# Routed-expert phase: two-buffer weight streaming for the first 16 expert pairs, with the per-layer-embedding gate units spread over those pairs

A Trainium2 kernel in raw Bass, reviewed for correctness before it was run.

## The reference

~~~python
import functools
import jax
import jax.numpy as jnp
from jax import lax
import numpy as np
D_MODEL = 1024
BATCH = 1
SEQ = 512
DEPTH = 1
DEC_BATCH = 8
DEC_SEQ = 8
PAST_LEN = 1024
PAGE_SIZE = 128
N_HEADS = 16
N_KV_HEADS = 2
HEAD_DIM = 64
GROUP = N_HEADS // N_KV_HEADS
WINDOW = 128
ATTN_BLOCK = WINDOW
Q_W = N_HEADS * HEAD_DIM
KV_W = N_KV_HEADS * HEAD_DIM
CONV_DIM = D_MODEL
CONV_WIDTH = 3
IN_SPLITS = (
    Q_W,
    Q_W + KV_W,
    Q_W + 2 * KV_W,
    Q_W + 2 * KV_W + CONV_DIM,
    Q_W + 2 * KV_W + 2 * CONV_DIM,
    Q_W + 2 * KV_W + 3 * CONV_DIM,
    Q_W + 2 * KV_W + 3 * CONV_DIM + D_MODEL,
)
IN_COLS = Q_W + 2 * KV_W + 3 * CONV_DIM + 2 * D_MODEL
N_EXPERTS = 64
TOP_K = 6
N_GROUPS = 8
TOPK_GROUPS = 4
EXPERT_FF = 256
SHARED_FF = 256
ROUTED_SCALE = 2.5
MOE_BLOCK = 128
PLE_DIM = 256
LN_EPS = 1e-5
DN_ALPHA = (2 * DEPTH) ** 0.25
DN_BETA = (8 * DEPTH) ** -0.25
kernel_name = "hybrid_swa_sink_shortconv_moe_deepnorm_step"
def layer_norm(x, g, b):
    xf = x.astype(jnp.float32)
    mu = jnp.mean(xf, axis=-1, keepdims=True)
    xc = xf - mu
    var = jnp.mean(xc * xc, axis=-1, keepdims=True)
    return (xc * lax.rsqrt(var + LN_EPS) * g + b).astype(x.dtype)
def sink_softmax(logits, valid, sinks):
    s = sinks.astype(jnp.float32).reshape(N_KV_HEADS, GROUP)[:, :, None, None]
    logits = jnp.where(valid, logits, -jnp.inf)
    m = jnp.maximum(jnp.max(logits, axis=-1, keepdims=True), s)
    e = jnp.where(valid, jnp.exp(logits - m), 0.0)
    return e / (jnp.sum(e, axis=-1, keepdims=True) + jnp.exp(s - m))
def swa_prompt(q, k, v, sinks):
    n, s = q.shape[:2]
    nb = s // ATTN_BLOCK
    qb = q.reshape(n, nb, ATTN_BLOCK, N_KV_HEADS, GROUP, HEAD_DIM)
    kb = k.reshape(n, nb, ATTN_BLOCK, N_KV_HEADS, HEAD_DIM)
    vb = v.reshape(n, nb, ATTN_BLOCK, N_KV_HEADS, HEAD_DIM)
    def with_prev(t):
        prev = jnp.concatenate([jnp.zeros_like(t[:, :1]), t[:, :-1]], axis=1)
        return jnp.concatenate([prev, t], axis=2)
    kk, vv = with_prev(kb), with_prev(vb)
    logits = jnp.einsum('nbqkgd,nbskd->nbkgqs', qb, kk,
                        preferred_element_type=jnp.float32) * (HEAD_DIM ** -0.5)
    qpos = jnp.arange(ATTN_BLOCK)[:, None] + ATTN_BLOCK
    kpos = jnp.arange(2 * ATTN_BLOCK)[None, :]
    rel = qpos - kpos
    band = (rel >= 0) & (rel < WINDOW)
    real = (jnp.arange(nb)[:, None] > 0) | (kpos >= ATTN_BLOCK)
    valid = (band[None] & real[:, None, :])[None, :, None, None]
    p = sink_softmax(logits, valid, sinks).astype(v.dtype)
    out = jnp.einsum('nbkgqs,nbskd->nbqkgd', p, vv).reshape(n, s, Q_W)
    wc = min(WINDOW, s)
    return out, k[:, s - wc:], v[:, s - wc:]
def swa_sample(q, k, v, sinks, cache_k, cache_v):
    n, s = q.shape[:2]
    wc = cache_k.shape[1]
    kk = jnp.concatenate([cache_k, k], axis=1)
    vv = jnp.concatenate([cache_v, v], axis=1)
    qg = q.reshape(n, s, N_KV_HEADS, GROUP, HEAD_DIM)
    logits = jnp.einsum('nqkgd,nskd->nkgqs', qg, kk,
                        preferred_element_type=jnp.float32) * (HEAD_DIM ** -0.5)
    rel = jnp.arange(s)[:, None] - (jnp.arange(wc + s)[None, :] - wc)
    valid = (rel >= 0) & (rel < WINDOW)
    p = sink_softmax(logits, valid, sinks).astype(v.dtype)
    out = jnp.einsum('nkgqs,nskd->nqkgd', p, vv).reshape(n, s, Q_W)
    return out, kk[:, s:], vv[:, s:]
def short_conv(u, prev, w):
    s = u.shape[1]
    full = jnp.concatenate([prev, u], axis=1)
    y = full[:, 0:s] * w[0]
    for j in range(1, CONV_WIDTH):
        y = y + full[:, j:j + s] * w[j]
    return y, full[:, s:]
def swiglu(x, wg, wu, wd):
    return (jax.nn.silu(x @ wg) * (x @ wu)) @ wd
def route(x2, w_router, router_bias):
    t = x2.shape[0]
    scores = jax.nn.sigmoid((x2 @ w_router).astype(jnp.float32))
    biased = scores + router_bias.astype(jnp.float32)
    grp = biased.reshape(t, N_GROUPS, N_EXPERTS // N_GROUPS)
    grp_score = jnp.sum(lax.top_k(grp, 2)[0], axis=-1)
    _, gidx = lax.top_k(grp_score, TOPK_GROUPS)
    gmask = jnp.sum(jax.nn.one_hot(gidx, N_GROUPS), axis=1) > 0
    emask = jnp.repeat(gmask, N_EXPERTS // N_GROUPS, axis=1)
    _, eidx = lax.top_k(jnp.where(emask, biased, -jnp.inf), TOP_K)
    gw = jnp.take_along_axis(scores, eidx, axis=-1)
    gw = gw / jnp.sum(gw, axis=-1, keepdims=True) * ROUTED_SCALE
    return eidx, gw
def routed_experts(x2, eidx, gw, w_e_gate, w_e_up, w_e_down):
    t, d = x2.shape
    a = t * TOP_K
    flat_e = eidx.reshape(-1)
    flat_tok = jnp.arange(a, dtype=jnp.int32) // TOP_K
    flat_w = gw.reshape(-1)
    order = jnp.argsort(flat_e)
    sorted_e = flat_e[order]
    counts = jnp.bincount(flat_e, length=N_EXPERTS)
    starts = jnp.cumsum(counts) - counts
    padded = (counts + MOE_BLOCK - 1) // MOE_BLOCK * MOE_BLOCK
    pad_end = jnp.cumsum(padded)
    pad_start = pad_end - padded
    dest = pad_start[sorted_e] + jnp.arange(a) - starts[sorted_e]
    n_blocks = -(-(a + N_EXPERTS * (MOE_BLOCK - 1)) // MOE_BLOCK)
    rows = n_blocks * MOE_BLOCK
    row_tok = jnp.full((rows,), t, jnp.int32).at[dest].set(flat_tok[order])
    row_w = jnp.zeros((rows,), jnp.float32).at[dest].set(flat_w[order])
    block_e = jnp.minimum(
        jnp.searchsorted(pad_end, jnp.arange(n_blocks) * MOE_BLOCK, side='right'),
        N_EXPERTS - 1)
    x_pad = jnp.concatenate([x2, jnp.zeros((1, d), x2.dtype)], axis=0)
    xb = x_pad[row_tok].reshape(n_blocks, MOE_BLOCK, d)
    def expert_block(args):
        xblk, e = args
        return swiglu(xblk, w_e_gate[e], w_e_up[e], w_e_down[e])
    yb = lax.map(expert_block, (xb, block_e)).reshape(rows, d)
    y = jax.ops.segment_sum(yb * row_w[:, None].astype(yb.dtype), row_tok, num_segments=t + 1)
    return y[:t].astype(x2.dtype)
def decoder_layer(h, p, attn_fn, conv_prev, lw):
    n, s, _ = h.shape
    z = h @ lw['w_in']
    q, k, v, c_b, c_c, c_h, g_a, g_c = jnp.split(z, IN_SPLITS, axis=-1)
    q = q.reshape(n, s, N_HEADS, HEAD_DIM)
    k = k.reshape(n, s, N_KV_HEADS, HEAD_DIM)
    v = v.reshape(n, s, N_KV_HEADS, HEAD_DIM)
    attn, new_k, new_v = attn_fn(q, k, v, lw['attn_sinks'])
    conv, new_conv = short_conv(c_c * c_h, conv_prev, lw['conv_w'])
    conv = c_b * conv
    merged = (jax.nn.sigmoid(g_a) * (attn @ lw['w_attn_out'])
              + jax.nn.sigmoid(g_c) * (conv @ lw['w_conv_out']))
    mix = merged @ lw['w_o']
    h = layer_norm(DN_ALPHA * h + mix, lw['ln1_g'], lw['ln1_b'])
    x2 = h.reshape(n * s, D_MODEL)
    eidx, gw = route(x2, lw['w_router'], lw['router_bias'])
    ffn = (swiglu(x2, lw['w_s_gate'], lw['w_s_up'], lw['w_s_down'])
           + routed_experts(x2, eidx, gw, lw['w_e_gate'], lw['w_e_up'], lw['w_e_down']))
    ple = jax.nn.sigmoid(h @ lw['w_ple_gate']) * (p @ lw['w_ple_proj'])
    h = layer_norm(DN_ALPHA * h + ffn.reshape(n, s, D_MODEL) + ple, lw['ln2_g'], lw['ln2_b'])
    return h, new_k, new_v, new_conv
def setup_inputs(seed: int = 0) -> dict:
    key = jax.random.key(seed)
    ks = jax.random.split(key, 32)
    def nrm(k, shape, scale):
        return jax.random.normal(k, shape, jnp.float32) * scale
    wc = min(WINDOW, PAST_LEN)
    return {
        'x_prompt': nrm(ks[0], (BATCH, SEQ, D_MODEL), 1.0),
        'x_sample': nrm(ks[1], (DEC_BATCH, DEC_SEQ, D_MODEL), 1.0),
        'p_prompt': nrm(ks[2], (DEPTH, BATCH, SEQ, PLE_DIM), 1.0),
        'p_sample': nrm(ks[3], (DEPTH, DEC_BATCH, DEC_SEQ, PLE_DIM), 1.0),
        'state_win_k': nrm(ks[4], (DEPTH, DEC_BATCH, wc, N_KV_HEADS, HEAD_DIM), 1.0),
        'state_win_v': nrm(ks[5], (DEPTH, DEC_BATCH, wc, N_KV_HEADS, HEAD_DIM), 1.0),
        'state_conv': nrm(ks[6], (DEPTH, DEC_BATCH, CONV_WIDTH - 1, CONV_DIM), 1.0),
        'w_in': nrm(ks[7], (DEPTH, D_MODEL, IN_COLS), D_MODEL ** -0.5),
        'attn_sinks': nrm(ks[8], (DEPTH, N_HEADS), 0.5),
        'conv_w': nrm(ks[9], (DEPTH, CONV_WIDTH, CONV_DIM), CONV_WIDTH ** -0.5),
        'w_attn_out': nrm(ks[10], (DEPTH, Q_W, D_MODEL), Q_W ** -0.5),
        'w_conv_out': nrm(ks[11], (DEPTH, CONV_DIM, D_MODEL), CONV_DIM ** -0.5),
        'w_o': nrm(ks[12], (DEPTH, D_MODEL, D_MODEL), D_MODEL ** -0.5 * DN_BETA),
        'ln1_g': 1.0 + nrm(ks[13], (DEPTH, D_MODEL), 0.01),
        'ln1_b': nrm(ks[14], (DEPTH, D_MODEL), 0.01),
        'w_router': nrm(ks[15], (DEPTH, D_MODEL, N_EXPERTS), D_MODEL ** -0.5),
        'router_bias': nrm(ks[16], (DEPTH, N_EXPERTS), 0.01),
        'w_e_gate': nrm(ks[17], (DEPTH, N_EXPERTS, D_MODEL, EXPERT_FF), D_MODEL ** -0.5),
        'w_e_up': nrm(ks[18], (DEPTH, N_EXPERTS, D_MODEL, EXPERT_FF), D_MODEL ** -0.5),
        'w_e_down': nrm(ks[19], (DEPTH, N_EXPERTS, EXPERT_FF, D_MODEL), EXPERT_FF ** -0.5 * DN_BETA),
        'w_s_gate': nrm(ks[20], (DEPTH, D_MODEL, SHARED_FF), D_MODEL ** -0.5),
        'w_s_up': nrm(ks[21], (DEPTH, D_MODEL, SHARED_FF), D_MODEL ** -0.5),
        'w_s_down': nrm(ks[22], (DEPTH, SHARED_FF, D_MODEL), SHARED_FF ** -0.5 * DN_BETA),
        'w_ple_gate': nrm(ks[23], (DEPTH, D_MODEL, D_MODEL), D_MODEL ** -0.5),
        'w_ple_proj': nrm(ks[24], (DEPTH, PLE_DIM, D_MODEL), PLE_DIM ** -0.5),
        'ln2_g': 1.0 + nrm(ks[25], (DEPTH, D_MODEL), 0.01),
        'ln2_b': nrm(ks[26], (DEPTH, D_MODEL), 0.01),
    }
def reference(x_prompt, x_sample, p_prompt, p_sample, state_win_k, state_win_v, state_conv,
              w_in, attn_sinks, conv_w, w_attn_out, w_conv_out, w_o, ln1_g, ln1_b,
              w_router, router_bias, w_e_gate, w_e_up, w_e_down, w_s_gate, w_s_up, w_s_down,
              w_ple_gate, w_ple_proj, ln2_g, ln2_b):
    hp, hs = x_prompt, x_sample
    kp_l, vp_l, cp_l, ks_l, vs_l, cs_l = [], [], [], [], [], []
    for i in range(DEPTH):
        lw = {
            'w_in': w_in[i], 'attn_sinks': attn_sinks[i], 'conv_w': conv_w[i],
            'w_attn_out': w_attn_out[i], 'w_conv_out': w_conv_out[i], 'w_o': w_o[i],
            'ln1_g': ln1_g[i], 'ln1_b': ln1_b[i], 'w_router': w_router[i],
            'router_bias': router_bias[i], 'w_e_gate': w_e_gate[i], 'w_e_up': w_e_up[i],
            'w_e_down': w_e_down[i], 'w_s_gate': w_s_gate[i], 'w_s_up': w_s_up[i],
            'w_s_down': w_s_down[i], 'w_ple_gate': w_ple_gate[i], 'w_ple_proj': w_ple_proj[i],
            'ln2_g': ln2_g[i], 'ln2_b': ln2_b[i],
        }
        conv0 = jnp.zeros((hp.shape[0], CONV_WIDTH - 1, CONV_DIM), hp.dtype)
        hp, kp, vp, cp = decoder_layer(hp, p_prompt[i], swa_prompt, conv0, lw)
        attn_s = functools.partial(swa_sample, cache_k=state_win_k[i], cache_v=state_win_v[i])
        hs, ks_, vs_, cs_ = decoder_layer(hs, p_sample[i], attn_s, state_conv[i], lw)
        kp_l.append(kp); vp_l.append(vp); cp_l.append(cp)
        ks_l.append(ks_); vs_l.append(vs_); cs_l.append(cs_)
    return (hp, hs, jnp.stack(kp_l), jnp.stack(vp_l), jnp.stack(cp_l),
            jnp.stack(ks_l), jnp.stack(vs_l), jnp.stack(cs_l))
_drawn_inputs = setup_inputs
def setup_inputs(seed=0):
    import zlib
    import numpy as np
    out = dict(_drawn_inputs(seed))
    spreads = {}
    factors = {'attn_sinks': 6.903, 'ln2_g': 5.598, 'ln2_b': 5.604}
    for name, (base, spread) in spreads.items():
        noise = np.random.default_rng([zlib.crc32(name.encode()), seed]).standard_normal(out[name].shape)
        drawn = base * np.exp(spread * noise) if base else spread * noise
        out[name] = jnp.asarray(drawn.astype(out[name].dtype))
    for name, factor in factors.items():
        out[name] = (out[name] * factor).astype(out[name].dtype)
    return out
~~~

## The kernel before

This version passed the check below.

Parts that the change does not touch are left out, as marked.

~~~python
from contextlib import ExitStack
import numpy as np
import concourse.bass as bass
from concourse import mybir
F32 = mybir.dt.float32
F32R = mybir.dt.float32r
BF16 = mybir.dt.bfloat16
I32 = mybir.dt.int32
U32 = mybir.dt.uint32
ALU = mybir.AluOpType
ACT = mybir.ActivationFunctionType
AX = mybir.AxisListType
P = 128
D = 1024
KC = D // P
SEQ, NB_S, S_S = 512, 8, 8
NS = NB_S * S_S
T = SEQ + NS
HALF = T // 2
NT = (T + P - 1) // P
N_HEADS, N_KV, HD = 16, 2, 64
NPAIR_H = N_HEADS // N_KV
WIN = 128
NBLK = SEQ // WIN
KEYS_S = WIN + NS
Q_W, KV_W = N_HEADS * HD, N_KV * HD
PLE = 256
NE, TOPK, NGRP, TOPG = 64, 6, 8, 4
FF = 256
ROUTED_SCALE = 2.5
ALPHA = 2 ** 0.25
LN_EPS = 1e-5
NPE = NE // 2
SLOT = 64
MAXPASS = NPE + T * TOPK // SLOT + 4
BIG = 1e30
PAD_V = 16000.0
COL_K, COL_CB = Q_W, Q_W + 2 * KV_W
COL_CC, COL_CH = COL_CB + D, COL_CB + 2 * D
COL_GA, COL_GC = COL_CB + 3 * D, COL_CB + 4 * D
GW = 256
Q_AT, GA_AT = (1, 2, 4, 6), (3, 5, 7, 8)
G_AO, G_C, G_GC, G_WO, G_END = 9, 13, 25, 33, 37
N_STEP = NBLK * NPAIR_H
N_UNITS = NT * D // GW
NSIG = 2
BUF_OF = (0, 1, 0, 1, 0, 1, 0, 2)
RING = (1, 0, 2)
GATE_SLOT = (1, 0, 0, 0)
TPAIR = 3
LAST_ORDER = (NT - 1, *range(NT - 1))
N_ON_PE = 4
def pack_constants():
    neg = -BIG
    ident = np.eye(P, dtype=np.float32)
    q, k = np.arange(P)[:, None] + P, np.arange(2 * P)[None]
    band = (q - k >= 0) & (q - k < WIN)
    first = band & (k >= P)
    mask_p = np.where(np.stack([first, band], 1), 0.0, neg).astype(np.float32).reshape(P, -1)
    row = np.arange(P)
    s_of = row % S_S
    mask_s = np.full((P, NB_S, KEYS_S), neg, np.float32)
    for b in range(NB_S):
# ... lines 64 to 70 left out
    iota64 = np.tile(np.arange(64, dtype=np.float32), (P, 1))
    iota128 = np.tile(np.arange(128, dtype=np.float32), (P, 1))
    iota_pass = np.tile(np.arange(MAXPASS, dtype=np.float32), (P, 1))
    side = np.tile((np.arange(NE) % 2 * SLOT).astype(np.float32), (P, 1))
# ... lines 75 to 87 left out
def decoder_step(nc, x_prompt, x_sample, p_prompt, p_sample, win_k, win_v, conv_state, w_in, sinks,
# ... lines 89 to 92 left out
    with ctx:
# ... lines 94 to 96 left out
        def sem(name):
            return ctx.enter_context(nc.semaphore(name))
# ... lines 99 to 173 left out
        proj = ctx.enter_context(nc.psum_tensor("proj", [P, 4, 512], F32))
        att = ctx.enter_context(nc.psum_tensor("att", [P, 4, 512], F32))
# ... lines 176 to 198 left out
        u_done, pr_ready, cv_hi, cv_lo = sem("u_done"), sem("pr_ready"), sem("cv_hi"), sem("cv_lo")
        mg_ready, mg_hi, mg_lo = sem("mg_ready"), sem("mg_hi"), sem("mg_lo")
        cn_tr, cn_out = sem("cn_tr"), sem("cn_out")
        st_out, win_out = sem("st_out"), sem("win_out")
        o_w2, o_w1, o_w0, o_x = 20480, 69632, 118784, 167936
        res = at("res", [P, NT, D], F32, o_a)
        xt_hi = at("xt_hi", [P, KC, T], F32R, o_w2)
        xt_lo = at("xt_lo", [P, KC, T], F32R, o_w2 + 18432)
        pp_raw, pp_lo = (at(n, [P, 2, D], d, o_x) for n, d in (("pp_raw", F32), ("pp_lo", F32R)))
        pp_hi = at("pp_hi", [P, 2, D], F32R, o_x + 8192)
        g1b1 = at("g1b1", [P, 2, D], F32, o_x + 16384)
        p_tok = at("p_tok", [P, NT, PLE], F32, o_x + 26624)
        pt_hi = at("pt_hi", [P, 2, T], F32R, o_x + 31744)
        pt_lo = at("pt_lo", [P, 2, T], F32R, o_x + 36352)
        ppo = [at(f"ppo{i}", [P, NT, 512], F32, o) for i, o in enumerate((o_w1 + 32768, o_w2 + 36864))]
        sig_g = at("sig_g", [P, NSIG, GW], F32, o_w2 + 47104)
        sw_raw = [at(f"sw_raw{i}", [P, KC * FF], F32, o_w0 + 16384 * i + 8192) for i in range(3)]
        sw_lo = [at(f"sw_lo{i}", [P, KC * FF], F32R, o_w0 + 16384 * i + 8192) for i in range(3)]
        sw_hi = [at(f"sw_hi{i}", [P, KC * FF], F32R, o_w0 + 16384 * i) for i in range(3)]
        hs_f = at("hs_f", [P, 2, T], F32, o_w1 + 43008)
        hs_lo = at("hs_lo", [P, 2, T], F32R, o_w1 + 43008)
        hs_hi = at("hs_hi", [P, 2, T], F32R, o_x + 16384)
        pg_raw = [at(f"pg_raw{i}", [P, KC * GW], F32, o_x + 16384 * i) for i in range(2)]
        pg_lo = [at(f"pg_lo{i}", [P, KC * GW], F32R, o_x + 16384 * i) for i in range(2)]
        pg_hi = [at(f"pg_hi{i}", [P, KC * GW], F32R, o_x + 16384 * i + 8192) for i in range(2)]
        cc2 = at("cc2", [P, C2_W], F32, o_w1)
        rbias = at("rbias", [P, NE], F32, o_w1 + 2560)
        rw_raw, rw_lo = (at(n, [P, KC, NE], d, o_w1 + 4096) for n, d in (("rw_raw", F32), ("rw_lo", F32R)))
        rw_hi = at("rw_hi", [P, KC, NE], F32R, o_w1 + 6144)
        lt = at("lt", [NE, T], F32, o_w1 + 8192)
        tri, ones = cc2[:, 0:P], cc2[:, P:2 * P]
        iota64, iota128 = cc2[:, 2 * P:2 * P + 64], cc2[:, 2 * P + 64:3 * P + 64]
        iota_pass = cc2[:, 3 * P + 64:3 * P + 64 + MAXPASS]
        side, val = cc2[:, 3 * P + 64 + MAXPASS:3 * P + 128 + MAXPASS], cc2[:, 3 * P + 128 + MAXPASS:C2_W]
        def ppo_of(u):
            j, t = u // NT, u % NT
            return ppo[j // 2][0:ntok(t), t, j % 2 * GW:(j % 2 + 1) * GW]
        NTK = NT * TOPK
        picked = at("picked", [P, NTK, NE], F32, o_w1 + 4096)
        tab_a = at("tab_a", [P, 2, TPAIR, P], F32, o_w1 + 4096)
        tab_b = at("tab_b", [P, 2, TPAIR, 2, MAXPASS], F32, o_w1 + 4096 + 8 * TPAIR * P)
        next_routing = [o_w1 + 11776]
        def rsm(name, shape, dt):
            size = {F32: 4, I32: 4, U32: 4, BF16: 2}[dt] * int(np.prod(shape[1:]))
            t = at(name, shape, dt, next_routing[0])
            next_routing[0] += (size + 31) // 32 * 32
            return t
        scores = rsm("scores", [P, NT, NE], F32)
        biased = rsm("biased", [P, NT, NE], F32)
        slot_map = rsm("slot_map", [P, NT, NE], F32)
        rank_i = rsm("rank_i", [P, NT, NE], I32)
        col_map = rsm("col_map", [P, NT, NE], F32)
# ... lines 251 to 283 left out
        x2_d = nc.dram_tensor("x2_rows", [T, D], F32)
        rows_d = nc.dram_tensor("expert_rows", [T * 8 + 1, D], F32)
# ... lines 286 to 327 left out
        QUADS = [(t, c) for t in range(NT) for c in range(2)]
        def at_step(n):
            return n // 8, n % 8 // 2, n // 8 * 2 + n % 2
        def ntok(t):
            return P if t < NT - 1 else NS
        def two(ap):
# ... lines 334 to 340 left out
        def split_hi(act, g, used=None, count=None):
# ... lines 342 to 350 left out
            else:
                nc.scalar.activation(w_hi[:, g.par, :], w_raw[:, g.par, :], ACT.Copy).then_inc(hi_done, 1)
        def split_lo(dve, g):
            dve.wait_ge(hi_done, g.v + 1)
# ... lines 355 to 358 left out
            else:
                nc.vector.tensor_tensor(w_lo[:, g.par, :], w_raw[:, g.par, :], w_hi[:, g.par, :].bitcast(F32),
                                        ALU.subtract).then_inc(w_ready, 1)
        def past(e, i):
            e.sem_inc(passed[i], 1)
        def pass_counts(e, p):
# ... lines 365 to 368 left out
        def _(sp):
# ... lines 370 to 408 left out
            with sp.Fori(0, 2) as it:
                for i in range(2):
# ... lines 411 to 413 left out
                    for e in range(2):
                        sp.dma_start(w_raw[e * HD:(e + 1) * HD, g.par, :].rearrange("p (c n) -> p c n", c=KC),
                                     wao[e][:, :, bass.ds(it * 2 * GW + i * GW, GW)]).then_inc(w_dma[g.par], 16)
            with sp.Fori(0, 2) as it:
                for i in range(6):
# ... lines 419 to 447 left out
            for t in range(NT):
                w = ntok(t)
                sp.wait_ge(x2_ready, t + 1)
                sp.dma_start(x2_d[t * P:t * P + w, :], res[0:w, t, :]).then_inc(x2_out, 16)
            def load_gate(j):
                i = GATE_SLOT[j]
                sp.dma_start(pg_raw[i][:, :].rearrange("p (c n) -> p c n", c=KC),
                             w_pg[0].rearrange("(c p) n -> p c n", p=P)[:, :, j * GW:(j + 1) * GW]).then_inc(pw_in[i], 16)
            def load_part(p, i, n):
                k, e = ((0, 0), (0, 1), (1, 0), (1, 1), (2, 0), (2, 1))[n]
                w, c = ((w_eg, KC), (w_eu, KC), (w_ed, 2))[k]
                src = w[0][bass.ds(p * 2 + e, 1)].rearrange("o (r c) n -> r (o c n)", c=c)
                sp.dma_start(w_exp[i][:, k, e, :], src).then_inc(w_exp_in[n], 16)
            def part_landed(p, n):
                sp.wait_ge(w_exp_in[n], p * 16)
                if not isinstance(p, int):
# ... lines 464 to 474 left out
            sp.wait_ge(sd_ready, 2 * NT)
            for n in range(4, 6):
                load_part(0, 0, n)
            def next_pair(p, i, before):
                done = sp.value_load(cum_pass[0:1, bass.ds(before, 1)], min_val=1, max_val=MAXPASS - 1)
                for first, freed in ((0, gate_mm), (2, gu_ready), (4, y_mm)):
                    sp.wait_ge(freed, done)
                    past(nc.sync, 4)
                    for n in range(first, first + 2):
                        part_landed(p, n)
                        load_part(p, i, n)
            def landed_and_load(p, parts):
                for n in parts:
                    part_landed(p, n)
                    load_part(p, BUF_OF[p], n)
            done = sp.value_load(cum_pass[0:1, 0:1], min_val=1, max_val=MAXPASS - 1)
            sp.wait_ge(gu_ready, done)
            past(nc.sync, 4)
            landed_and_load(2, range(4))
            sp.wait_ge(ppo_added, 1)
            landed_and_load(1, range(4, 6))
            landed_and_load(2, range(4, 6))
            sp.wait_ge(u_ready, 2 * NT)
            load_gate(2)
            for p in range(3, 7):
                next_pair(p, BUF_OF[p], p - 2)
                if p == 4:
                    sp.wait_ge(u_ready, 3 * NT)
                    load_gate(3)
            sp.wait_ge(u_ready, 4 * NT)
            sp.wait_ge(res_done, 1)
            for n in range(6):
                part_landed(7, n)
                load_part(7, BUF_OF[7], n)
            with sp.Fori(0, (NPE - 8) // 3) as it:
                for i in range(3):
                    next_pair(it * 3 + (8 + i), RING[i], it * 3 + (5 + i))
            sp.wait_ge(all_out, 1)
            for t in LAST_ORDER:
                w = ntok(t)
                rows = rows_d[t * P * 8:(t * P + w) * 8, :].rearrange("(p j) n -> p j n", j=8)
                sp.dma_start(part[t][0:w, :, :], rows[:, 0:TOPK, :]).then_inc(part_in[t], 16)
            for n, t in enumerate(LAST_ORDER):
                w = ntok(t)
                sp.wait_ge(y_done, n + 1)
                dst = y_prompt[0, t * P:(t + 1) * P] if t < NT - 1 else y_sample.rearrange("b s n -> (b s) n")
                sp.dma_start(dst, res[0:w, t, :]).then_inc(y_out, 16)
            sp.wait_ge(y_out, NT * 16)
        @block.gpsimd
        def _(pool):
            nc.gpsimd.memset(k_t[:, 0:WIN], 0.0).then_inc(zeroed, 1)
            nc.gpsimd.memset(v_tok[:, 0, :], 0.0).then_inc(zeroed, 1)
# ... lines 527 to 542 left out
            def ple_product(u):
                o = ppo_of(u)
                w = ntok(u % NT)
                pool.wait_ge(u_sig, u + 1)
                nc.gpsimd.tensor_tensor(o, o, sig_g[0:w, u % NSIG, :], ALU.mult).then_inc(u_mul, 1)
            pool.wait_ge(pw_hi, 1)
# ... lines 549 to 594 left out
        def _(act):
# ... lines 596 to 602 left out
            for n, (t, c) in enumerate(QUADS):
                act.wait_ge(tr_x, n + 1)
                w = ntok(t)
                nc.scalar.activation(h_hi[:, 4 * c:4 * c + 4, t * P:t * P + w],
                                     att[:, n % 4, :].rearrange("p (c n) -> p c n", c=4)[:, :, 0:w],
                                     ACT.Copy).then_inc(x_hi, 1)
                if n == 5:
                    split_hi(act, Step(0))
            split_hi(act, Step(1))
            act.wait_ge(mm_ready[0], 1)
            nc.scalar.activation(two(k_t[:, WIN:]), slot(0), ACT.Copy).then_inc(mm_free[0], 1)
            def query(j):
                act.wait_ge(mm_ready[0], Q_AT[j] + 1)
                nc.scalar.activation(two(q_t[:, 2 * j, :]), slot(0), ACT.Copy, scale=HD ** -0.5).then_inc(mm_free[0], 1)
            def gate_row(j):
                act.wait_ge(mm_ready[1], GA_AT[j] + 1)
                nc.scalar.activation(two(gate_a[:, 2 * j + 1, :]), slot(1), ACT.Copy).then_inc(mm_free[1], 1)
            split_hi(act, Step(2))
            query(0)
            act.wait_ge(tr_kv, 1)
            nc.scalar.activation(cache_kt[:, :, :].rearrange("p (a b) n -> p a (b n)", a=2), att[:, 2:4, :],
                                 ACT.Copy).then_inc(ckt_ready, 1)
            for n in range(N_STEP + 3):
                if n < N_STEP:
# ... lines 627 to 633 left out
                if 2 <= n < N_STEP + 2:
# ... lines 635 to 638 left out
                    nc.scalar.activation(p_t[:, :, :, m % 4, :], att[:, 2, :].rearrange("p (g c q) -> p c g q", g=2, c=2),
                                         ACT.Copy).then_inc(pt_read, 1)
                if n < 24 and n % 4 == 1:
                    split_hi(act, Step(3 + n // 4))
# ... lines 643 to 648 left out
                if n >= 4 and n % 2 == 0:
# ... lines 650 to 652 left out
                    nc.scalar.activation(mix_hi[:, 2 * j:2 * j + 2, blk * P:(blk + 1) * P],
                                         att[:, 3, 0:256].rearrange("p (m q) -> p m q", m=2),
                                         ACT.Copy).then_inc(o_hi, 1)
            act.wait_ge(s_sub, 1)
            nc.scalar.activation(s_s[:, :, :], s_s[:, :, :], ACT.Exp)
# ... lines 658 to 660 left out
            nc.scalar.activation(ps_t[:, :, :].rearrange("p (a b) n -> p a (b n)", a=2), att[:, 0:2, :],
                                 ACT.Copy).then_inc(s_trc, 1)
            act.wait_ge(s_pv, 1)
            nc.scalar.activation(mix_hi[:, :, SEQ:T].rearrange("p m (b s) -> p b m s", b=NB_S),
                                 att[:, 0, :].rearrange("p (b m s) -> p b m s", b=NB_S, m=8),
                                 ACT.Copy).then_inc(s_oh, 1)
            with act.Fori(0, 2) as it:
                for h in range(2):
# ... lines 669 to 673 left out
            with act.Fori(0, 2) as it:
                for jj in range(2):
                    for k in range(3):
                        gb = G_C + 3 * jj + k
                        split_hi(act, Step(gb + 1, it, 6))
                        for i in range(2):
                            if k == 0:
                                act.wait_ge(mm_ready[i], it * 6 + gb + 1)
                                act.wait_ge(u_done, it * 4 + 2 * jj + 1)
                                nc.scalar.activation(two(cc_t[:, i, :]), slot(i), ACT.Copy).then_inc(mm_free[i], 1)
                            if k == 2:
                                act.wait_ge(pr_ready, it * 4 + 2 * jj + i + 1)
                                act.wait_ge(mm_ready[1], G_AO + 4)
                                nc.scalar.activation(row(mix_hi, it * 4 + 2 * jj + i), prod[i][:, :],
                                                     ACT.Copy).then_inc(cv_hi, 1)
            act.wait_ge(cn_tr, 1)
            nc.scalar.activation(cn_tok[:, :].rearrange("p (a n) -> p a n", a=2), att[0:18, 0:2, :],
                                 ACT.Copy).then_inc(cn_out, 1)
            with act.Fori(0, 4) as it:
                split_hi(act, Step(G_GC + 1, it, 2))
# ... lines 694 to 698 left out
                for i in range(2):
                    act.wait_ge(mg_ready, it * 2 + 2 + i)
                    nc.scalar.activation(row(merged_hi, it * 2 + i), prod[i][:, :], ACT.Copy).then_inc(mg_hi, 1)
            act.wait_ge(p_tr, 1)
            for c in range(2):
                nc.scalar.activation(pt_hi[:, c, 0:SEQ], att[:, 1 + c, :], ACT.Copy)
            nc.scalar.activation(pt_hi[:, :, SEQ:T], att[:, 3, 0:2 * NS].rearrange("p (c n) -> p c n", c=2),
                                 ACT.Copy).then_inc(p_hi, 1)
            act.wait_ge(mm_ready[1], G_WO)
            for j in range(3):
                split_hi(act, Step(G_WO + j + 1), wo_ready, j * NT + 1)
                if j == 0:
                    act.wait_ge(ld_pp, 16)
                    nc.scalar.activation(pp_hi[:, :, :], pp_raw[:, :, :], ACT.Copy).then_inc(pp_hi_done, 1)
            act.wait_ge(ld_rt, 48)
            nc.scalar.activation(rw_hi[:, :, :], rw_raw[:, :, :], ACT.Copy).then_inc(rw_h, 1)
            def root(t):
                w = ntok(t)
# ... lines 717 to 720 left out
            for t in range(NT):
                w = ntok(t)
                for c in range(2):
                    n = 2 * t + c
                    act.wait_ge(pp_mm, n + 1)
                    nc.scalar.activation(ppo[c][0:w, t, :], att[0:w, 1 + n % 3, :],
                                         ACT.Copy).then_inc(pp_read, 1)
                for c in range(2):
                    n = 2 * t + c
                    act.wait_ge(x2_tr, n + 1)
                    nc.scalar.activation(xt_hi[:, 4 * c:4 * c + 4, t * P:t * P + w],
                                         proj[:, n % 4, :].rearrange("p (c n) -> p c n", c=4)[:, :, 0:w],
                                         ACT.Copy).then_inc(x2_hi, 1)
                if 1 <= t < 4:
                    act.wait_ge(sw_in[t - 1], 16)
                    nc.scalar.activation(sw_hi[t - 1][:, :], sw_raw[t - 1][:, :], ACT.Copy).then_inc(sw_hi_done, 1)
            def gate_hi(j):
                i = GATE_SLOT[j]
                act.wait_ge(pw_in[i], 16 * max(j, 1))
                nc.scalar.activation(pg_hi[i][:, :], pg_raw[i][:, :], ACT.Copy).then_inc(pw_hi, 1)
            gate_hi(0)
            gate_hi(1)
            act.wait_ge(lt_mm, 1)
            nc.scalar.activation(two(lt[:, :]), proj[0:NE, 0:2, 0:HALF], ACT.Copy).then_inc(lt_ready, 1)
            act.wait_ge(rt_ready, 1)
            logits = att[:, 3, 0:NT * NE].rearrange("p (t n) -> p t n", t=NT)
# ... lines 747 to 749 left out
                act.wait_ge(su_ready, m + 1)
                nc.scalar.activation(two(hs_f[:, m, :]), (proj, att)[m][:, 0:2, 0:HALF], ACT.Sigmoid).then_inc(ss_ready, 1)
            def xt_half(k):
                act.wait_ge(xtr, k + 1)
                nc.scalar.activation(xt[:, 0:4, :].rearrange("p c n -> p (c n)"), proj[:, 0, :], ACT.Copy).then_inc(xt_a, 1)
            def gate_sigmoid(u):
                w = ntok(u % NT)
                act.wait_ge(u_ready, u + 1)
                if u >= NSIG:
                    act.wait_ge(u_mul, u - NSIG + 1)
                nc.scalar.activation(sig_g[0:w, u % NSIG, :], gate_bank(u)[0:w, :], ACT.Sigmoid).then_inc(u_sig, 1)
            for u in range(NT):
                gate_sigmoid(u)
            act.wait_ge(hs_ready, 2)
            nc.scalar.activation(hs_hi[:, :, :], hs_f[:, :, :], ACT.Copy).then_inc(hs_hd, 1)
            xt_half(0)
            act.wait_ge(routed, 1)
            count, odd = (act.alloc_register(n) for n in ("pass_count_a", "pass_odd_a"))
            act.reg_mov(count, 0)
            act.reg_mov(odd, 0)
            def passes(p):
                with act.Fori(0, pass_counts(act, p)):
                    k = act.snap(count, min_val=0, max_val=MAXPASS - 3)
                    side_of = act.snap(odd, min_val=0, max_val=1)
                    act.wait_ge(gate_mm, k + 1)
                    nc.scalar.activation(sg[:, :], att[:, 0, 0:FF], ACT.Sigmoid).then_inc(sg_ready, 1)
                    act.wait_ge(htr, k + 1)
                    nc.scalar.activation(ht_e[:, :, :].rearrange("p c n -> p (c n)"), att[:, 1, 0:FF], ACT.Copy).then_inc(ht_ready, 1)
                    xt_half(k + 1)
                    act.wait_ge(y_mm, k + 1)
                    act.wait_ge(y_free, k + 1)
                    past(nc.scalar, 0)
                    nc.scalar.activation(ysb[:, bass.ds(side_of, 1), 0:512].rearrange("p o n -> p (o n)"), proj[:, 2, :],
                                         ACT.Copy, scale=tabw[:, bass.ds(k, 1)]).then_inc(y_a, 1)
                    act.reg_add(count, count, 1)
                    act.reg_mul(odd, odd, -1)
                    act.reg_add(odd, odd, 1)
            for p in range(5):
                passes(p)
                if p in (1, 3):
                    gate_hi(2 + p // 3)
                if p in (0, 2, 4):
                    for u in range((1 + p // 2) * NT, (2 + p // 2) * NT):
                        gate_sigmoid(u)
            for i, g in enumerate((ln2_g, ln2_b)):
                act.dma_start(g2b2[:, i, :], g[0].partition_broadcast(P)).then_inc(ld_ln2, 16)
            with act.Fori(0, NPE - 5) as it:
                passes(it + 5)
            for n, t in enumerate(LAST_ORDER):
                act.wait_ge(var_ready, NT + n + 1)
                root(t)
        @block.tensor
        def _(pe):
            nc.tensor.sem_inc(u_done, 1)
            nc.tensor.sem_inc(mg_ready, 1)
            def chunk(g, i, c, src_hi, src_lo):
                if c == 0:
                    if i == 0:
                        pe.wait_ge(w_ready, g.v + 1)
                    if g.base >= 1:
                        pe.wait_ge(mm_free[i], g.v)
                for n, (w, x) in enumerate(((w_hi, src_hi), (w_hi, src_lo), (w_lo, src_hi))):
                    lhs = w[:, g.par, :].rearrange("p (c n) -> p c n", c=KC)[:, c, i * P:(i + 1) * P]
# ... lines 813 to 992 left out
            for t in range(NT):
                w = ntok(t)
                for c in range(2):
                    n = 2 * t + c
                    if n >= 3:
                        pe.wait_ge(pp_read, n - 2)
                    wide_products(pp_hi, pp_lo, t, c, pt_hi, pt_lo, att[0:w, 1 + n % 3, :]).then_inc(pp_mm, 1)
                pe.wait_ge(x2_ready, t + 1)
# ... lines 1001 to 1018 left out
            last.then_inc(lt_mm, 1)
            pe.wait_ge(pp_read, 2 * NT)
            def logits_by_token():
                pe.wait_ge(lt_ready, 1)
# ... lines 1023 to 1052 left out
            def table_products(m):
# ... lines 1054 to 1059 left out
                last.then_inc(tb_used, 1)
            def gate_unit(u):
                j, t = u // NT, u % NT
                w = ntok(t)
# ... lines 1064 to 1069 left out
                if u >= 2:
                    pe.wait_ge(u_sig, u - 1)
                for c in range(KC):
                    for n, (x, v) in enumerate(((xt_hi, whi), (xt_hi, wlo), (xt_lo, whi))):
                        last = nc.tensor.matmul(gate_bank(u)[0:w, :], x[:, c, t * P:t * P + w], v[:, c, :],
                                                start=(c == 0 and n == 0), stop=(c == KC - 1 and n == 2))
                last.then_inc(u_ready, 1)
            def turn(k, halves=(0, 1)):
                if 0 in halves:
# ... lines 1079 to 1101 left out
            pe.wait_ge(sd_read, 2 * NT)
            pe.wait_ge(u_sig, NT)
            count = pe.alloc_register("pass_count")
            pe.reg_mov(count, 0)
            def pair(p, i):
                gate, up = ([w_exp[i][:, m, e, :].rearrange("p (c n) -> p c n", c=KC) for e in range(2)] for m in range(2))
                down = [w_exp[i][:, 2, e, :].rearrange("p (c n) -> p c n", c=2) for e in range(2)]
# ... lines 1109 to 1112 left out
                with pe.Fori(0, n_of_pair):
# ... lines 1114 to 1116 left out
                    for m, weights, done in ((0, gate, gate_mm), (2, up, gu_ready)):
# ... lines 1118 to 1120 left out
                        for c in range(KC):
                            for e in range(2):
                                last = nc.tensor.matmul(att[e * SLOT:(e + 1) * SLOT, m, 0:FF], xt[:, c, e * SLOT:(e + 1) * SLOT],
                                                        weights[e][:, c, :], start=(c == 0), stop=(c == KC - 1))
                        last.then_inc(done, 1)
                    turn(k + 1, (0,))
                    pe.wait_ge(h_ready, k + 1)
# ... lines 1128 to 1130 left out
                    turn(k + 1, (1,))
                    for n in range(4, 6):
                        pe.wait_ge(w_exp_in[n], p * 16 + 16)
                    pe.wait_ge(ht_ready, k + 1)
                    pe.wait_ge(y_a, k + 1)
                    pe.wait_ge(y_dv, k + 1)
                    for c in range(2):
                        for half in range(2):
                            for e in range(2):
                                last = nc.tensor.matmul(proj[e * SLOT:(e + 1) * SLOT, 2 + half, :],
                                                        ht_e[:, c, e * SLOT:(e + 1) * SLOT],
                                                        down[e][:, c, half * 512:(half + 1) * 512],
                                                        start=(c == 0), stop=(c == 1))
                    last.then_inc(y_mm, 1)
                    pe.reg_add(count, count, 1)
            for p in range(8):
                pair(p, BUF_OF[p])
                if p in (0, 2, 4):
                    for u in range((1 + p // 2) * NT, (2 + p // 2) * NT):
                        gate_unit(u)
                    pe.wait_ge(u_sig, (2 + p // 2) * NT)
            with pe.Fori(0, (NPE - 8) // 3) as it:
                for i in range(3):
                    pair(it * 3 + (8 + i), RING[i])
            for n, t in enumerate(LAST_ORDER):
                w = ntok(t)
                pe.wait_ge(part_in[t], 16)
                if n >= 4:
                    pe.wait_ge(part_added, n - 3)
                for half in range(2):
                    for j in range(N_ON_PE):
                        last = nc.tensor.matmul(sum_banks(n)[0:w, half, :], ident[0:w, 0:w],
                                                part[t][0:w, j, half * 512:(half + 1) * 512],
                                                start=(j == 0), stop=(j == N_ON_PE - 1))
                last.then_inc(part_sum, 1)
        @block.vector
        def _(dve):
            for n, (t, c) in enumerate(QUADS):
                dve.wait_ge(x_hi, n + 1)
# ... lines 1170 to 1211 left out
            for n in range(N_STEP + 4):
                if n < N_STEP:
# ... lines 1214 to 1225 left out
                    dve.drain()
                    nc.vector.tensor_tensor(ds[:, r, :], nm[:, r, :], sink16[:, pair:16:8], ALU.add).then_inc(nm_ready, 1)
                if 24 <= n < N_STEP:
                    b = n - 24
                    dve.wait_ge(sl_ready, b + 1)
                    nc.vector.tensor_tensor(s_s[:, b, :], att[:, b % 2, 256:256 + KEYS_S], mask_s[:, b, :],
                                            ALU.add).then_inc(sl_read, 1)
                if 1 <= n <= N_STEP:
                    r = (n - 1) % 2
# ... lines 1235 to 1243 left out
                if n == N_STEP:
# ... lines 1245 to 1248 left out
                    nc.vector.tensor_tensor(s_s[:, :, :], s_s[:, :, :],
                                            nm_s[:, :].unsqueeze(2).to_broadcast([P, NB_S, KEYS_S]), ALU.add).then_inc(s_sub, 1)
                if n < 24 and n % 4 == 2:
                    split_lo(dve, Step(3 + n // 4))
# ... lines 1253 to 1347 left out
            with dve.Fori(0, 4) as it:
                split_lo(dve, Step(G_GC + 1, it, 2))
                split_lo(dve, Step(G_GC + 2, it, 2))
                for i in range(2):
# ... lines 1352 to 1354 left out
                    dve.drain()
                    nc.vector.tensor_tensor(prod[i][:, :], prod[i][:, :], row(gate_a, it * 2 + i), ALU.add).then_inc(mg_ready, 1)
                for i in range(2):
                    dve.wait_ge(mg_hi, it * 2 + i + 1)
# ... lines 1359 to 1403 left out
            for t in range(NT):
                w = ntok(t)
                r = res[0:w, t, 2 * GW:4 * GW]
                dve.wait_ge(wo_ready, 2 * NT + t + 2)
                nc.vector.scalar_tensor_tensor(r, r, ALPHA, tile_bank(t)[0:w, :], ALU.mult, ALU.add).then_inc(wo_read, 1)
                dve.drain()
                for j in range(2, 4):
# ... lines 1411 to 1418 left out
            for t in range(NT):
                transposed_low(t)
            def gate_lo(j):
                i = GATE_SLOT[j]
                dve.wait_ge(pw_hi, j + 1)
# ... lines 1424 to 1592 left out
            dve.drain().then_inc(routed, 1)
            dve.wait_ge(x2_out, 16 * NT)
            for n, (t, c) in enumerate(QUADS):
                w = ntok(t)
                r = res[0:w, t, c * 512:(c + 1) * 512]
                dve.wait_ge(sd_ready, n + 1)
                nc.vector.scalar_tensor_tensor(r, r, ALPHA, sd_bank(n)[0:w, :], ALU.mult, ALU.add).then_inc(sd_read, 1)
            def xt_half(k):
                dve.wait_ge(xtr, k + 1)
                nc.vector.tensor_copy(xt[:, 4:8, :].rearrange("p c n -> p (c n)"), proj[:, 1, :]).then_inc(xt_d, 1)
            xt_half(0)
            dve.wait_ge(u_mul, NT)
            dve.drain()
            for t in range(NT):
                r = res[0:ntok(t), t, 0:GW]
                nc.vector.tensor_tensor(r, r, ppo_of(t), ALU.add)
            count, odd = (dve.alloc_register(n) for n in ("pass_count_v", "pass_odd_v"))
            dve.reg_mov(count, 0)
            dve.reg_mov(odd, 0)
            def passes(p):
                with dve.Fori(0, pass_counts(dve, p)):
                    k = dve.snap(count, min_val=0, max_val=MAXPASS - 3)
                    side_of = dve.snap(odd, min_val=0, max_val=1)
                    dve.wait_ge(sg_ready, k + 1)
                    nc.vector.tensor_tensor(sg[:, :], sg[:, :], att[:, 0, 0:FF], ALU.mult)
                    dve.drain()
                    dve.wait_ge(gu_ready, k + 1)
                    past(nc.vector, 2)
                    nc.vector.tensor_tensor(h_e[:, :], sg[:, :], att[:, 2, 0:FF], ALU.mult).then_inc(h_ready, 1)
                    xt_half(k + 1)
                    dve.wait_ge(y_mm, k + 1)
                    dve.wait_ge(y_free, k + 1)
                    past(nc.vector, 2)
                    nc.vector.tensor_scalar(ysb[:, bass.ds(side_of, 1), 512:D].rearrange("p o n -> p (o n)"), proj[:, 3, :],
                                            tabw[:, bass.ds(k, 1)], None, ALU.mult).then_inc(y_dv, 1)
                    dve.reg_add(count, count, 1)
                    dve.reg_mul(odd, odd, -1)
                    dve.reg_add(odd, odd, 1)
            def ple_add(u):
                j, t = u // NT, u % NT
                w = ntok(t)
                r = res[0:w, t, j * GW:(j + 1) * GW]
                dve.wait_ge(u_sig, u + 1)
                nc.vector.tensor_tensor(ppo_of(u), ppo_of(u), sig_g[0:w, u % NSIG, :], ALU.mult).then_inc(u_mul, 1)
                dve.drain()
                return nc.vector.tensor_tensor(r, r, ppo_of(u), ALU.add)
            for p in range(5):
                passes(p)
                if p in (1, 3):
                    gate_lo(2 + p // 3)
                if p in (0, 2, 4):
                    for u in range((1 + p // 2) * NT, (2 + p // 2) * NT):
                        last = ple_add(u)
                if p == 0:
                    last.then_inc(ppo_added, 1)
            last.then_inc(res_done, 1)
            with dve.Fori(0, NPE - 5) as it:
                passes(it + 5)
            dve.wait_ge(ld_ln2, 32)
            for n in range(NT + 1):
                if n < NT:
                    t = LAST_ORDER[n]
                    w = ntok(t)
                    dve.wait_ge(part_in[t], 16)
                    for j in range(N_ON_PE, TOPK):
                        nc.vector.tensor_tensor(res[0:w, t, :], res[0:w, t, :], part[t][0:w, j, :], ALU.add)
                        dve.drain()
                    dve.wait_ge(part_sum, n + 1)
                    r = res[0:w, t, :].rearrange("p (a n) -> p a n", a=2)
                    nc.vector.tensor_tensor(r, r, sum_banks(n)[0:w, :, :], ALU.add).then_inc(part_added, 1)
                    dve.drain()
                    for c in range(2):
# ... lines 1665 to 1670 left out
_INS = ["x_prompt", "x_sample", "p_prompt", "p_sample", "state_win_k", "state_win_v", "state_conv", "w_in", "attn_sinks",
        "conv_w", "w_attn_out", "w_conv_out", "w_o", "ln1_g", "ln1_b", "w_router", "router_bias", "w_e_gate", "w_e_up",
        "w_e_down", "w_s_gate", "w_s_up", "w_s_down", "w_ple_gate", "w_ple_proj", "ln2_g", "ln2_b"]
_OUTS = [(1, SEQ, D), (NB_S, S_S, D), (1, 1, WIN, N_KV, HD), (1, 1, WIN, N_KV, HD), (1, 1, 2, D),
         (1, NB_S, WIN, N_KV, HD), (1, NB_S, WIN, N_KV, HD), (1, NB_S, 2, D)]
def kernel(**inputs):
# ... lines 1677 to 1682 left out
    for name, a in data:
        arrays[f"in_{name}_dram"] = a
        args.append(nc.dram_tensor(f"in_{name}_dram", a.shape, mybir.dt.from_np(a.dtype), kind="ExternalInput").ap())
    for i, shape in enumerate(_OUTS):
        args.append(nc.dram_tensor(f"out_{i}_dram", shape, F32, kind="ExternalOutput").ap())
# ... lines 1688 to 1691 left out
~~~

## The change

The change spreads the remaining 15 gate units over the first 15 expert pairs, instead of running them in three bursts of five after pairs 0, 2 and 4. Two weight buffers alternate for pairs 0 to 15. The third buffer joins at pair 16, once the gate operands it overlays are no longer needed. The second quarter of the embedding product is copied to a small side buffer, `ppo_1`, so that the last parts of pair 1's weights can load before any pass runs. Each engine's static pair loop is lengthened to match, and the remaining pairs run in a dynamic loop.

~~~diff
--- before.py
+++ after.py
@@ -43,10 +43,14 @@
 G_AO, G_C, G_GC, G_WO, G_END = 9, 13, 25, 33, 37
 N_STEP = NBLK * NPAIR_H
 N_UNITS = NT * D // GW
 NSIG = 2
-BUF_OF = (0, 1, 0, 1, 0, 1, 0, 2)
-RING = (1, 0, 2)
+N_TWO = 16
+BUF_OF = (0, 1) * (N_TWO // 2) + (2,)
+RING = (0, 1, 2)
+UNITS_AT = {0: (5,), 1: (6,), 2: (7,), 3: (8,), 4: (9,), 7: (10,), 8: (11, 12), 9: (13, 14),
+            12: (15,), 13: (16, 17), 14: (18, 19)}
+GATE_SPLIT_AT = {6: 2, 11: 3}
 GATE_SLOT = (1, 0, 0, 0)
 TPAIR = 3
 LAST_ORDER = (NT - 1, *range(NT - 1))
 N_ON_PE = 4
@@ -210,8 +214,9 @@
         p_tok = at("p_tok", [P, NT, PLE], F32, o_x + 26624)
         pt_hi = at("pt_hi", [P, 2, T], F32R, o_x + 31744)
         pt_lo = at("pt_lo", [P, 2, T], F32R, o_x + 36352)
         ppo = [at(f"ppo{i}", [P, NT, 512], F32, o) for i, o in enumerate((o_w1 + 32768, o_w2 + 36864))]
+        ppo_1 = at("ppo_1", [P, NT, GW], F32, o_x + 27648)
         sig_g = at("sig_g", [P, NSIG, GW], F32, o_w2 + 47104)
         sw_raw = [at(f"sw_raw{i}", [P, KC * FF], F32, o_w0 + 16384 * i + 8192) for i in range(3)]
         sw_lo = [at(f"sw_lo{i}", [P, KC * FF], F32R, o_w0 + 16384 * i + 8192) for i in range(3)]
         sw_hi = [at(f"sw_hi{i}", [P, KC * FF], F32R, o_w0 + 16384 * i) for i in range(3)]
@@ -231,8 +236,10 @@
         iota_pass = cc2[:, 3 * P + 64:3 * P + 64 + MAXPASS]
         side, val = cc2[:, 3 * P + 64 + MAXPASS:3 * P + 128 + MAXPASS], cc2[:, 3 * P + 128 + MAXPASS:C2_W]
         def ppo_of(u):
             j, t = u // NT, u % NT
+            if j == 1:
+                return ppo_1[0:ntok(t), t, :]
             return ppo[j // 2][0:ntok(t), t, j % 2 * GW:(j % 2 + 1) * GW]
         NTK = NT * TOPK
         picked = at("picked", [P, NTK, NE], F32, o_w1 + 4096)
         tab_a = at("tab_a", [P, 2, TPAIR, P], F32, o_w1 + 4096)
@@ -486,30 +493,22 @@
             def landed_and_load(p, parts):
                 for n in parts:
                     part_landed(p, n)
                     load_part(p, BUF_OF[p], n)
-            done = sp.value_load(cum_pass[0:1, 0:1], min_val=1, max_val=MAXPASS - 1)
-            sp.wait_ge(gu_ready, done)
-            past(nc.sync, 4)
-            landed_and_load(2, range(4))
-            sp.wait_ge(ppo_added, 1)
+            sp.wait_ge(ppo_added, 2)
             landed_and_load(1, range(4, 6))
-            landed_and_load(2, range(4, 6))
-            sp.wait_ge(u_ready, 2 * NT)
-            load_gate(2)
-            for p in range(3, 7):
+            for p in range(2, N_TWO):
                 next_pair(p, BUF_OF[p], p - 2)
-                if p == 4:
-                    sp.wait_ge(u_ready, 3 * NT)
-                    load_gate(3)
+                if p in GATE_SPLIT_AT:
+                    j = GATE_SPLIT_AT[p]
+                    sp.wait_ge(u_ready, j * NT)
+                    load_gate(j)
             sp.wait_ge(u_ready, 4 * NT)
             sp.wait_ge(res_done, 1)
-            for n in range(6):
-                part_landed(7, n)
-                load_part(7, BUF_OF[7], n)
-            with sp.Fori(0, (NPE - 8) // 3) as it:
+            landed_and_load(N_TWO, range(6))
+            with sp.Fori(0, (NPE - 1 - N_TWO) // 3) as it:
                 for i in range(3):
-                    next_pair(it * 3 + (8 + i), RING[i], it * 3 + (5 + i))
+                    next_pair(it * 3 + (N_TWO + 1 + i), RING[i], it * 3 + (N_TWO - 2 + i))
             sp.wait_ge(all_out, 1)
             for t in LAST_ORDER:
                 w = ntok(t)
                 rows = rows_d[t * P * 8:(t * P + w) * 8, :].rearrange("(p j) n -> p j n", j=8)
@@ -761,8 +760,10 @@
             for u in range(NT):
                 gate_sigmoid(u)
             act.wait_ge(hs_ready, 2)
             nc.scalar.activation(hs_hi[:, :, :], hs_f[:, :, :], ACT.Copy).then_inc(hs_hd, 1)
+            act.wait_ge(pp_read, 2 * NT)
+            nc.scalar.activation(ppo_1[:, :, :], ppo[0][:, :, GW:2 * GW], ACT.Copy).then_inc(ppo_added, 1)
             xt_half(0)
             act.wait_ge(routed, 1)
             count, odd = (act.alloc_register(n) for n in ("pass_count_a", "pass_odd_a"))
             act.reg_mov(count, 0)
@@ -783,19 +784,18 @@
                                          ACT.Copy, scale=tabw[:, bass.ds(k, 1)]).then_inc(y_a, 1)
                     act.reg_add(count, count, 1)
                     act.reg_mul(odd, odd, -1)
                     act.reg_add(odd, odd, 1)
-            for p in range(5):
+            for p in range(N_TWO):
                 passes(p)
-                if p in (1, 3):
-                    gate_hi(2 + p // 3)
-                if p in (0, 2, 4):
-                    for u in range((1 + p // 2) * NT, (2 + p // 2) * NT):
-                        gate_sigmoid(u)
+                if p in GATE_SPLIT_AT:
+                    gate_hi(GATE_SPLIT_AT[p])
+                for u in UNITS_AT.get(p, ()):
+                    gate_sigmoid(u)
             for i, g in enumerate((ln2_g, ln2_b)):
                 act.dma_start(g2b2[:, i, :], g[0].partition_broadcast(P)).then_inc(ld_ln2, 16)
-            with act.Fori(0, NPE - 5) as it:
-                passes(it + 5)
+            with act.Fori(0, NPE - N_TWO) as it:
+                passes(it + N_TWO)
             for n, t in enumerate(LAST_ORDER):
                 act.wait_ge(var_ready, NT + n + 1)
                 root(t)
         @block.tensor
@@ -1142,17 +1142,16 @@
                                                         down[e][:, c, half * 512:(half + 1) * 512],
                                                         start=(c == 0), stop=(c == 1))
                     last.then_inc(y_mm, 1)
                     pe.reg_add(count, count, 1)
-            for p in range(8):
+            for p in range(N_TWO + 1):
                 pair(p, BUF_OF[p])
-                if p in (0, 2, 4):
-                    for u in range((1 + p // 2) * NT, (2 + p // 2) * NT):
-                        gate_unit(u)
-                    pe.wait_ge(u_sig, (2 + p // 2) * NT)
-            with pe.Fori(0, (NPE - 8) // 3) as it:
+                for u in UNITS_AT.get(p, ()):
+                    gate_unit(u)
+                    pe.wait_ge(u_sig, u + 1)
+            with pe.Fori(0, (NPE - 1 - N_TWO) // 3) as it:
                 for i in range(3):
-                    pair(it * 3 + (8 + i), RING[i])
+                    pair(it * 3 + (N_TWO + 1 + i), RING[i])
             for n, t in enumerate(LAST_ORDER):
                 w = ntok(t)
                 pe.wait_ge(part_in[t], 16)
                 if n >= 4:
@@ -1604,9 +1603,10 @@
             dve.wait_ge(u_mul, NT)
             dve.drain()
             for t in range(NT):
                 r = res[0:ntok(t), t, 0:GW]
-                nc.vector.tensor_tensor(r, r, ppo_of(t), ALU.add)
+                last = nc.vector.tensor_tensor(r, r, ppo_of(t), ALU.add)
+            last.then_inc(ppo_added, 1)
             count, odd = (dve.alloc_register(n) for n in ("pass_count_v", "pass_odd_v"))
             dve.reg_mov(count, 0)
             dve.reg_mov(odd, 0)
             def passes(p):
@@ -1635,18 +1635,17 @@
                 dve.wait_ge(u_sig, u + 1)
                 nc.vector.tensor_tensor(ppo_of(u), ppo_of(u), sig_g[0:w, u % NSIG, :], ALU.mult).then_inc(u_mul, 1)
                 dve.drain()
                 return nc.vector.tensor_tensor(r, r, ppo_of(u), ALU.add)
-            for p in range(5):
+            for p in range(N_TWO):
                 passes(p)
-                if p in (1, 3):
-                    gate_lo(2 + p // 3)
-                if p in (0, 2, 4):
-                    for u in range((1 + p // 2) * NT, (2 + p // 2) * NT):
-                        last = ple_add(u)
-                if p == 0:
-                    last.then_inc(ppo_added, 1)
+                if p in GATE_SPLIT_AT:
+                    gate_lo(GATE_SPLIT_AT[p])
+                for u in UNITS_AT.get(p, ()):
+                    last = ple_add(u)
             last.then_inc(res_done, 1)
+            with dve.Fori(0, NPE - N_TWO) as it:
+                passes(it + N_TWO)
             with dve.Fori(0, NPE - 5) as it:
                 passes(it + 5)
             dve.wait_ge(ld_ln2, 32)
             for n in range(NT + 1):
~~~

## The check

The check is the build for the chip, then a run in the instruction-level simulator with its race detector on. The run must end, and the outputs must be finite and agree with the reference within bounds. The ways it can end:

A. it passes
B. a data race: two accesses to the same memory (SBUF, PSUM or DRAM) that nothing orders, a PSUM bank conflict among them
C. a semaphore race: a wait that different increments can meet, or an increment or clear that is not ordered with a wait and can change what the wait sees
D. deadlock or hang: instructions wait on each other for ever, whether the build finds the cycle, the simulator stops, or the run times out
E. NaN or inf turns up in an output or on the way
F. wrong values: finite, but they differ from the reference by more than the check allows
G. a read of memory that was never written or still holds another tile's data, or an access out of bounds
H. the build refuses the kernel: no space, an operand or instruction that the hardware rules do not allow, or a check of the builder such as low-precision accumulation
I. the chip stops the program with an error

## The review, before the run

**Pass counts per engine (least trusted place).** PE, ACT and DVE must each visit the 32 pairs exactly once, because the pass semaphores are compared with a running `count` that is never reset.
- PE runs `range(N_TWO + 1)`, pairs 0 to 16. It then runs (32-1-16)//3 = 5 trips of three, pairs 17 to 31. That is 32 pairs.
- ACT runs `range(N_TWO)` and then `act.Fori(0, NPE - N_TWO)`: 16 + 16 = 32.
- SP loads pairs 2 to 15, then pair 16, then 17 to 31. With the earlier loads of pairs 0 and 1 that is 32.
- DVE runs `range(N_TWO)`, then `with dve.Fori(0, NPE - N_TWO)` with `passes(it + N_TWO)`. That already makes 32. The old loop `with dve.Fori(0, NPE - 5)` with `passes(it + 5)` still follows as an unchanged line, so DVE visits 27 more pairs, 5 to 31.

Let N be the total number of passes. After the first 32 pairs DVE's `count` is N. The leftover loop's first non-empty pair snaps k = N and issues `dve.wait_ge(sg_ready, k + 1)`. ACT increments `sg_ready` once per pass, N times in all, so the wait for N + 1 is never met.

DVE therefore never reaches `dve.wait_ge(ld_ln2, 32)` or the `part_added` increments. PE then stops at `pe.wait_ge(part_added, n - 3)` for n = 4. ACT stops on `var_ready` and SP on `y_done`. The `max_val=MAXPASS - 3` bound (87) does not exclude k = N first, since N is at most about 86.

**Weight buffers.** `BUF_OF` alternates 0 and 1, with pair 16 in buffer 2. In the ring, pair 17 reuses buffer 0 after pair 14, 18 reuses buffer 1 after 15, and 19 reuses buffer 2 after 16. The index `it * 3 + (N_TWO - 2 + i)` gives exactly these. `landed_and_load(16, ...)` waits for 256 = 16 × 16. Safe.

**Buffer 2 over the gate operands.** It appears to overlay `xt_hi`, `xt_lo`, `ppo[1]` and `sig_g`. SP waits for `u_ready` 20 and `res_done`. The latter is attached to unit 19's add, emitted at p = 14; that is late enough.

**`ppo_added`.** There is one increment from ACT's copy and one from DVE's last quarter-0 add, and SP waits for 2. Only both together meet it, and neither depends on a pass. Safe.

**`ppo_1`.** It spans o_x+27648 to 32768, inside `pg_hi[1]`. PE last reads that in units 0 to 4, and ACT has waited for `u_ready` 5. DVE reads `ppo_1` after `u_sig`, which ACT increments later. Pool multiplies columns 0:256 while ACT copies columns 256:512, so the two are disjoint.

**Copy extent.** `ppo[0][:, :, GW:2 * GW]` reads all 128 partitions, but tile 4 wrote only 64. The other rows hold whatever an earlier phase left, and nothing reads their copies. They matter only if those bytes were never written. The hidden layout of the first phase probably covers them, but no shown line proves it.

**Gate slot 0.** `load_gate(2)` waits for `u_ready` 10 (unit 9, p = 4), and the split comes at p = 6, before unit 10 at p = 7. `load_gate(3)` waits for 15 (unit 14, p = 9), and the split comes at p = 11, before unit 15 at p = 12. `pw_in[0]` reaches 32 and then 48, as `gate_hi` expects. No cycle.

**Gate PSUM banks.** PE now waits for `u_sig` u + 1 after every unit, which is stricter than before. Each unit still starts at a pair boundary, as it did in the version that passed.

**Build.** Apart from `ppo_1`, shapes and dtypes are unchanged.

Chances: A 2%, B 3%, C 2%, D 85%, E 2%, F 1%, G 2%, H 3%, I 0%.

Forecast: D

## The result

The version read memory that it had not written, or went out of bounds.

~~~text
RuntimeError: Attempt to read data for sbuf tensor ppo0_130 (id: 87) accessed memory that's potentially conflicting with
  - w_lo_56 (line 100, 
~~~

## The repair

A later version passed the same check. Against the failing version:

~~~diff
--- before.py
+++ after.py
@@ -756,19 +756,20 @@
                 act.wait_ge(u_ready, u + 1)
                 if u >= NSIG:
                     act.wait_ge(u_mul, u - NSIG + 1)
                 nc.scalar.activation(sig_g[0:w, u % NSIG, :], gate_bank(u)[0:w, :], ACT.Sigmoid).then_inc(u_sig, 1)
             for u in range(NT):
                 gate_sigmoid(u)
             act.wait_ge(hs_ready, 2)
             nc.scalar.activation(hs_hi[:, :, :], hs_f[:, :, :], ACT.Copy).then_inc(hs_hd, 1)
             act.wait_ge(pp_read, 2 * NT)
-            nc.scalar.activation(ppo_1[:, :, :], ppo[0][:, :, GW:2 * GW], ACT.Copy).then_inc(ppo_added, 1)
+            nc.scalar.activation(ppo_1[:, 0:NT - 1, :], ppo[0][:, 0:NT - 1, GW:2 * GW], ACT.Copy)
+            nc.scalar.activation(ppo_1[0:NS, NT - 1, :], ppo[0][0:NS, NT - 1, GW:2 * GW], ACT.Copy).then_inc(ppo_added, 1)
             xt_half(0)
             act.wait_ge(routed, 1)
             count, odd = (act.alloc_register(n) for n in ("pass_count_a", "pass_odd_a"))
             act.reg_mov(count, 0)
             act.reg_mov(odd, 0)
             def passes(p):
                 with act.Fori(0, pass_counts(act, p)):
                     k = act.snap(count, min_val=0, max_val=MAXPASS - 3)
                     side_of = act.snap(odd, min_val=0, max_val=1)
@@ -1639,20 +1640,18 @@
             for p in range(N_TWO):
                 passes(p)
                 if p in GATE_SPLIT_AT:
                     gate_lo(GATE_SPLIT_AT[p])
                 for u in UNITS_AT.get(p, ()):
                     last = ple_add(u)
             last.then_inc(res_done, 1)
             with dve.Fori(0, NPE - N_TWO) as it:
                 passes(it + N_TWO)
-            with dve.Fori(0, NPE - 5) as it:
-                passes(it + 5)
             dve.wait_ge(ld_ln2, 32)
             for n in range(NT + 1):
                 if n < NT:
                     t = LAST_ORDER[n]
                     w = ntok(t)
                     dve.wait_ge(part_in[t], 16)
                     for j in range(N_ON_PE, TOPK):
                         nc.vector.tensor_tensor(res[0:w, t, :], res[0:w, t, :], part[t][0:w, j, :], ALU.add)
                         dve.drain()
~~~

## Which parts matter

Each of these was run through the same check:

- only the part of the repair at lines 765 to 765 (from `nc.scalar.activation(ppo_1[:, :, :], ppo[0][:, :, GW:2 * GW], ACT.Copy`) of the failing version: deadlocked ("DeadlockException: Deadlock detected! / simulate(): machine quiescent with 43 timeline(s) still parked — deadlock: /   core 0 I-1017: parked on SemWait { wait: SyncWait { sync_type: semaphore, id: 254, ant_name: Some("y_done"), wait_mode: sem_ge_imm, wait_value: Some(1), wait_reg: None }, receive_overhead_ns: 0 }")
- only the part of the repair at lines 1648 to 1649 (from `with dve.Fori(0, NPE - 5) as it:`) of the failing version: read memory that it had not written, or went out of bounds, as before

## Why

The check stopped on a read. The line is ACT's new side copy:

`nc.scalar.activation(ppo_1[:, :, :], ppo[0][:, :, GW:2 * GW], ACT.Copy).then_inc(ppo_added, 1)`

Its source covers all 128 partitions of all five token tiles. The last tile is only half full. T = 512 + 64 = 576, so NT = 5, and `ntok(4)` returns NS = 64.

The shown fill of `ppo` is `nc.scalar.activation(ppo[c][0:w, t, :], att[0:w, 1 + n % 3, :],` with `w = ntok(t)`. For t = 4 it writes partitions 0 to 63 only. Every other shown access goes through `ppo_of`, which also cuts at `ntok(t)`. In the shown code, partitions 64 to 127 of tile 4 are therefore never written through `ppo[0]`.

In bytes, `ppo[0]` starts at o_w1 + 32768 = 102400. A tile takes 512 × 4 = 2048 bytes per partition. Columns 256 to 511 of tile 4 lie at 102400 + 4 × 2048 + 1024 = 111616, up to 112640. In the upper 64 partitions those bytes were never taken over by `ppo[0]`. The tool names the tensor being read as `ppo0_130` and the first conflicting tensor as `w_lo_56`, the low half of the split weights in the projection phase. The copy reads bytes that still belong to `w_lo`.

Synchronisation is not the cause. `act.wait_ge(pp_read, 2 * NT)` holds the copy until all ten fills are done, but no fill touches those rows.

The failing version has a second, independent fault: the old loop `with dve.Fori(0, NPE - 5) as it:` was left after the new `with dve.Fori(0, NPE - N_TWO) as it:`. It comes later in time. ACT's copy precedes `xt_half(0)` and every pass. DVE reaches the extra loop only after 32 pairs, whose passes wait for ACT's `sg_ready`. So the read is refused first.

The runs of parts separate the two:
- With only the line 765 repair, the read is accepted and the program deadlocks. The one parked wait printed is for `y_done` at 1.
- With only the extra loop removed, the same read fault returns.

In code order, SP's `sp.wait_ge(y_done, n + 1)` comes after its `part` loads. DVE's extra loop comes before its final accumulation, where `part_added` is signalled. DVE, asking for a pass beyond the last, would hold up the output phase, and SP would wait for a row tile that is never finished. The printed text does not show DVE's own parked instruction, so that link is read from the code.

The repair of line 765 splits the copy. Tiles 0 to 3 use all partitions, and tile 4 uses `ppo[0][0:NS, NT - 1, GW:2 * GW]`. Now the source lies within what was written, and `ppo_of` never asks for the dropped rows. This removes the read rather than hiding it. The single `ppo_added` increment moves to the second copy, so SP's wait for 2 is unchanged. Removing the extra loop has nothing to do with the read fault, but the passing version needs both parts.

The tool line is cut off after `line 100, `, so further conflicting tensors may have been listed. The address of `w_lo` is not printed; the overlap rests on the tool's word.

## On a chip

The code suggests that only the checker objects to this read: the stale rows would land in partitions 64 to 127 of `ppo_1` tile 4, which `ppo_of` never uses, so no output would change. The leftover DVE loop is another matter: the hang guide in the Trainium skill ("Debugging Trainium Hangs") lists unsatisfiable semaphore waits as a cause of kernel hangs, so that fault would be expected to stop a chip too (not run).

## The review in hindsight

The review reached the right line and then let it go. Under "Copy extent" it noted that tile 4 wrote only 64 partitions, and said of the other rows: "They matter only if those bytes were never written." That was the wrong step. It assumed that bytes left by an earlier phase are fit to read, and it took "The hidden layout of the first phase probably covers them" as reassurance. Coverage by an earlier tensor was itself the fault, since for a copy like this one the check refuses to read one tensor through bytes that another still owns.

The shown lines were enough to suspect it: the fill through `ppo[c][0:w, t, :]`, the bare `[:, :, ...]` in the new copy, and the placement of `ppo` by `at` at an offset inside reused space. That `w_lo` lies there is in lines left out.

The deadlock it forecast is real. The run with only line 765 repaired deadlocked, and the leftover loop it named is what the other part removes. Order decided which fault was reported: the copy stands before the first pass and the extra loop after the last, so a refusal at the copy had to come first. G was given 2%.

## What to carry to other kernels

When a change copies or moves a whole buffer, compare the partitions it reads with those the writers fill, tile by tile, and look first at a short last tile. In overlaid memory, leftover bytes of an earlier tensor are not a safe source for this check, even if nothing uses the copied values. When two faults are suspected, place both in execution order; a fault that stops the run hides those that come after it. After lengthening loops on several engines, count the trips on each and look for an old loop left behind.
